# A change to a kernel

A Trainium2 kernel in Tile. Each change is traced through the code before it is run; then its result is given, and at the end why.

## The inputs

From the reference program:

~~~python
D_MODEL = 1024
BATCH = 1
SEQ = 256
DEPTH = 1
CONV_WIDTH = 512
CONV_KERNEL = 31
N_HEADS = 8
QK_NOPE_DIM = 64
QK_ROPE_DIM = 32
V_HEAD_DIM = 64
Q_LORA_RANK = 384
KV_LORA_RANK = 256
ROPE_THETA = 10000.0
Q_BLOCK = 128
QK_HEAD_DIM = QK_NOPE_DIM + QK_ROPE_DIM
MLA_WIDTH = N_HEADS * V_HEAD_DIM
D_FF = 2816
FFN_KERNEL = 3
N_BRANCHES = 2
NORM_EPS = 1e-6
IN_SPLITS = (2 * CONV_WIDTH, Q_LORA_RANK, KV_LORA_RANK, QK_ROPE_DIM, N_BRANCHES * D_MODEL)
D_IN = 2 * CONV_WIDTH + Q_LORA_RANK + KV_LORA_RANK + QK_ROPE_DIM + N_BRANCHES * D_MODEL
DEPTH_2 = 2
CHUNK = 64
RMS_EPS = 1e-6
POOL_WINDOWS = (2, 4, 8, 16)
N_POOL_GROUPS = len(POOL_WINDOWS)
POOL_WIDTH = D_MODEL // 2
POOL_GROUP = POOL_WIDTH // N_POOL_GROUPS
CONV_CH = D_MODEL // 2
CONV_K = 3
MIX_IN0 = POOL_WIDTH + 3 * CONV_CH
HEAD_DIM = 64
N_Q_HEADS = D_MODEL // HEAD_DIM
N_KV_HEADS = 2
Q_PER_KV = N_Q_HEADS // N_KV_HEADS
WINDOW = 128
WINDOW_CHUNKS = -(-WINDOW // CHUNK)
N_BUCKETS = 32
MAX_DISTANCE = 128
def setup_inputs(seed=0):
    out = dict(first_inputs(seed))
    for name, value in second_inputs(seed + 1).items():
        if name != "x":
            out[name + "_2"] = value
    return out
def setup_inputs(seed=0):
    import zlib
    import numpy as np
    out = dict(_drawn_inputs(seed))
    spreads = {}
    factors = {'conv_ln_b': 2.702,
     'q_norm_g': 8.0,
     'kv_norm_g': 3.246,
     'ev_norm_ffn_2': 3.09,
     'od_norm_mix_2': 3.952,
     'od_sinks_2': 64.0,
     'od_b_o_2': 10.242,
     'od_norm_ffn_2': 2.67,
     'final_norm_2': 23.222,
     'od_b_qkv_2': 3.76}
    for name, (base, spread) in spreads.items():
        noise = np.random.default_rng([zlib.crc32(name.encode()), seed]).standard_normal(out[name].shape)
        drawn = base * np.exp(spread * noise) if base else spread * noise
        out[name] = __import__('jax').numpy.asarray(drawn.astype(out[name].dtype))
    for name, factor in factors.items():
        out[name] = (out[name] * factor).astype(out[name].dtype)
    return out
~~~

## The kernel

This version passes the check below. Parts that the changes do not touch are left out, as marked.

~~~python
import math
from collections import deque
from contextlib import ExitStack
import numpy as np
import concourse.bass as bass
import concourse.bacc as bacc
import concourse.tile as tile
from concourse import mybir
from concourse.bass_utils import run_bass_kernel_spmd
F32 = mybir.dt.float32
F32R = mybir.dt.float32r
I32 = mybir.dt.int32
AF = mybir.ActivationFunctionType
ALU = mybir.AluOpType
AX = mybir.AxisListType
PSUM = bass.MemoryType.PSUM
T = 256
D = 1024
KD = 8
FF = 2816
KF = 22
FE = 3584
NE = 8
H1 = 8
EPS = 1e-6
BAND = 384
TWO_PI = 6.283185307179586
# ... lines 28 to 30 left out
NCAP = 128
EARLY = 0
MANUAL = False
N_MORE = 5
LEAD0 = 8
LEAD1 = 13
N_HALF = 5
AHEAD = 3
NBG = 5
PG = 8
HASTE = 300
CONV_FIRST = 15
BRIEF = {"hl", "bias", "xqh", "xql", "K", "Q", "gate", "V", "P", "cy", "csq"}
PLAIN = {("conv_in", 0), ("conv_in", 1)} | {("gates", i) for i in range(PG)}
N_MM = 5
N_RAW = 6
N_PAIR = 26
def _tiles(w, cols, k0=0, kn=None):
    kt = w.shape[0] // 128
    kn = kt if kn is None else kn
    v = w.reshape(kt, 128, w.shape[1])[k0:k0 + kn][:, :, cols]
    return np.ascontiguousarray(v.transpose(1, 0, 2)).reshape(128, -1)
def _span(a, n):
    return np.arange(a, a + n)
def _perm_heads():
    return np.concatenate([np.concatenate([_span(64 * i, 64), _span(64 * (8 + i), 64)]) for i in range(8)])
def _dense_chunks():
    out = []
    def full(name, tag, k, starts, n=256):
        for s in starts:
            out.append((name, tag, _span(s, n), 0, k))
# ... lines 62 to 69 left out
    full("w_in", "gates", 8, [1696 + 256 * i for i in range(EARLY)])
    for half in range(2):
        cols = []
        for h in range(4 * half, 4 * half + 4):
            b = 96 * h
            cols += [_span(b, 96), _span(b + 80, 16), _span(b + 64, 16)]
        out.append(("w_uq", "uq", np.concatenate(cols), 0, 3))
    kn = np.concatenate([_span(128 * h, 64) for h in range(8)])
    vn = kn + 64
    out.append(("w_ukv", "ukv", np.concatenate([kn, vn]), 0, 2))
    full("w_in", "gates", 8, [1696 + 256 * i for i in range(EARLY, 8)])
    full("w_conv_out", "conv_out", 4, [0, 512], 512)
# ... lines 82 to 85 left out
    def down(name, tag):
        for c in range(4):
            for k0, kn in ((0, 8), (8, 8), (16, 6)):
                out.append((name, tag, _span(256 * c, 256), k0, kn))
    down("w_ffn_down", "down1")
    full("ev_w_in_2", "ev_in", 8, [0, 256, 1024, 1536, 1280, 1792, 512, 768])
# ... lines 92 to 102 left out
CHUNKS = _dense_chunks()
SIZES = [len(c[2]) * c[4] for c in CHUNKS]
STARTS = np.concatenate([[0], np.cumsum(SIZES)]).astype(np.int64) * 128
_VECS = [
# ... lines 107 to 109 left out
    ("ev_conv_w_2", 12), ("ev_norm_ffn_2", 8), ("od_norm_mix_2", 8), ("b_q", 8), ("b_kv", 2),
    ("od_b_o_2", 8), ("od_norm_ffn_2", 8), ("od_router_2", 64), ("trig", 3), ("count", 64),
]
POFF = {}
NP = 0
# ... lines 115 to 117 left out
def _vec(a):
    a = np.asarray(a)
    a = a.reshape(-1, a.shape[-1])
    r, c = a.shape
    return np.ascontiguousarray(a.reshape(r, c // 128, 128).transpose(2, 1, 0)).reshape(128, -1)
def _trig_columns():
    inv = (1.0 / (np.float32(10000.0) ** (np.arange(0, 32, 2, dtype=np.float32) / np.float32(32)))).astype(np.float32)
    p = np.arange(128)
    freq = inv[p % 16]
    turn = np.where(p < 96, 0.25, np.where(p < 112, 0.5, 0.0)).astype(np.float32)
    phase = (turn.astype(np.float64) * TWO_PI).astype(np.float32)
    return np.stack([freq, turn, phase], 1).astype(np.float32)
def _counts():
    t = np.arange(16, dtype=np.float32) + 1
    rows = [np.float32(1.0) / np.minimum(t, np.float32(w)) for w in (2, 4, 8, 16)]
    return np.broadcast_to(np.concatenate(rows).astype(np.float32), (128, 64))
def _buckets():
    nb, ex = 16, 8
    rel = np.arange(BAND) - 255
    n = np.abs(rel)
    nf = np.maximum(n, 1).astype(np.float32)
    large = ex + (np.log(nf / np.float32(ex)) / np.float32(math.log(128 / ex)) * np.float32(nb - ex)).astype(np.int32)
    large = np.minimum(large, nb - 1)
    b = np.where(rel > 0, nb, 0) + np.where(n < ex, n, large)
    return (np.arange(32)[:, None] == b[None, :]).astype(np.float32)
def _at(j, part):
    if part == 4:
        return 6 * j + 8 if j < 6 else 40
    return part + (6 * j - 2 if j else 0)
def _square_consts():
    i = np.eye(128, dtype=np.float32)
    u = np.triu(np.ones((128, 128), np.float32), 1)
    j = np.broadcast_to(np.arange(128, dtype=np.float32), (128, 128))
    return np.concatenate([i, u, j], 1)
def _layout(a):
# ... lines 153 to 156 left out
    wd = np.empty(int(STARTS[-1]), np.float32)
    for (name, _, cols, k0, kn), s, z in zip(CHUNKS, STARTS, SIZES):
        wd[s:s + 128 * z] = _tiles(g[name], cols, k0, kn).reshape(-1)
    o = np.ascontiguousarray(g["od_w_o_2"][_perm_heads()])
    for i, c in enumerate(CHUNKS):
        if c[1] == "od_out":
            wd[STARTS[i]:STARTS[i + 1]] = _tiles(o, c[2]).reshape(-1)
    we = np.empty((NE, 42, 128, 2048), np.float32)
    for n, base in (("od_exp_gate_2", 0), ("od_exp_up_2", 2)):
        w = g[n].reshape(NE, 2, 4, 128, 7, 512).transpose(0, 4, 1, 3, 2, 5).reshape(NE, 7, 2, 128, 2048)
        for j in range(7):
            we[:, _at(j, base):_at(j, base) + 2] = w[:, j]
    w = g["od_exp_down_2"].reshape(NE, 7, 2, 2, 128, 1024).transpose(0, 1, 2, 4, 3, 5).reshape(NE, 7, 2, 128, 2048)
    for j in range(7):
        we[:, _at(j, 4):_at(j, 4) + 2] = w[:, j]
    g["b_q"] = g["od_b_qkv_2"][:1024][_perm_heads()]
    g["b_kv"] = g["od_b_qkv_2"][1024:]
    g["trig"], g["count"] = _trig_columns(), _counts()
    g["od_router_2"] = np.ascontiguousarray(g["od_router_2"].T)
    pv = np.empty((128, NP), np.float32)
    for n, (s, c) in POFF.items():
        pv[:, s:s + c] = g[n] if n in ("trig", "count") else _vec(g[n])
    return {
        "x_t": np.ascontiguousarray(g["x"][0].reshape(T, 8, 128).transpose(2, 1, 0)).reshape(128, 2048),
# ... lines 181 to 184 left out
        "sinks": g["od_sinks_2"].reshape(1, 16),
        "final": g["final_norm_2"].reshape(1, D),
    }
class Stream:
    def __init__(self, k, srcs, plain):
        self.k, self.srcs, self.plain, self.wide, self.lead = k, srcs, plain, None, LEAD0
        self.loaded = self.split = self.used = 0
        self.halves = [(i, q) for i, (_, n) in enumerate(srcs) for q in range(1 if i in plain else -(-n // 1024))]
        self.raw, self.parts = {}, {}
    def load(self, upto):
        nc = self.k.nc
        while self.loaded < min(upto, len(self.srcs)):
            i = self.loaded
            ap, n = self.srcs[i]
            more = self.wide is not None and (i - self.wide) % (N_RAW + N_MORE) < N_MORE
            t = (self.k.more if more else self.k.raw).tile([128, 2048], F32, name="raw")
            nc.sync.dma_start(t[:, :n], ap)
            self.raw[i] = t
            self.loaded += 1
    def halve(self):
        nc = self.k.nc
        i, q = self.halves[self.split]
        self.split += 1
        self.load(i + 1)
        t, n = self.raw[i], self.srcs[i][1]
        if i in self.plain:
            self.parts[i] = [(t, None, n)]
            return
        n = min(1024, n - 1024 * q)
        hi = self.k.whi.tile([128, 1024], F32R, name="whi")
        lo = self.k.wlo.tile([128, 1024], F32R, name="wlo")
        v = t[:, 1024 * q:1024 * q + n]
        nc.scalar.activation(hi[:, :n], v, AF.Copy)
        nc.vector.tensor_sub(lo[:, :n], v, hi[:, :n].bitcast(F32))
        self.parts.setdefault(i, []).append((hi, lo, n))
    def next(self, kn):
        i = self.used
        self.load(i + self.lead)
        while self.split < len(self.halves) and (self.halves[self.split][0] <= i or self.ahead(i) < AHEAD):
            self.halve()
        self.used += 1
        cols = self.srcs[i][1] // kn
        out = []
        for hi, lo, n in self.parts.pop(i):
            out += [(hi[:, c:c + cols], lo if lo is None else lo[:, c:c + cols]) for c in range(0, n, cols)]
        return out
    def ahead(self, i):
        return sum(len(v) for j, v in self.parts.items() if j > i)
class Act:
    def __init__(self, tiles):
        self.p = tiles
    def __getitem__(self, i):
        return self.p[i // 2][:, i % 2]
class Body:
    def __init__(self, tc, ctx, aps, dbg=None, stop=None):
        self.tc, self.nc, self.ctx, self.a, self.dbg_aps, self.stop = tc, tc.nc, ctx, aps, dbg or {}, stop
        self.bg = deque()
    def dbg(self, name, act, n=128):
        if name in self.dbg_aps:
            for i, t in enumerate(act.p):
                t = t if t.dtype == F32 else t.bitcast(F32)
                self.nc.gpsimd.dma_start(self.dbg_aps[name][:n, 2 * i:2 * i + 2], t[:n])
    def par(self, name, i=0, n=1):
        s, _ = POFF[name]
        return self.vecs[:, s + i:s + i + n]
    def pair(self, name, dt=F32, shape=(128, 2, 256)):
        return (self.bp if name in BRIEF and self.bp else self.pp).tile(list(shape), dt, name=name, tag="pair")
    def act(self, name, n, dt=F32):
        return Act([self.pair(name, dt) for _ in range(n // 2)])
    def parts(self, name, n=8):
        return self.act(name + "h", n, F32R), self.act(name + "l", n, F32R)
    def row(self, name, shape=(128, 256), dt=F32):
        return self.rp.tile(list(shape), dt, name=name, tag="row")
    def small(self, name, n):
        return self.sm.tile([128, n], F32, name=name, tag=f"s{n}")
    def bank(self, shape=(128, 2, 256), name="mm", bufs=N_MM):
        return self.ps.tile(list(shape), F32, name=name, bufs=bufs)
    def aux(self, shape=(128, 2, 256)):
        return self.bank(shape, "aux", 8 - N_MM)
    def run_bg(self, n=1):
        for _ in range(n):
            while self.bg:
                g = self.bg[0]
                if next(g, "end") == "end":
                    self.bg.popleft()
                    continue
                self.bg.rotate(-1)
                break
    def drain_bg(self):
        while self.bg:
            self.run_bg()
    def mm(self, out, a, b, start, stop):
        self.nc.tensor.matmul(out, a, b, start=start, stop=stop, skip_group_check=True)
    def next(self, kn):
        self.w = self.st.next(kn)
    def mm3(self, ps, kn, nf, x, k0=0, first=True, last=True, c0=0):
        for k, (hi, lo) in enumerate(self.w):
            xh, xl = (None, None) if lo is None else (x[0][k0 + k], x[1][k0 + k])
            for f in range(nf):
                cs = slice(c0 + 128 * f, c0 + 128 * f + 128)
                if lo is None:
                    self.mm(ps[:, f], hi[:, cs], x[2][k0 + k], first and k == 0 and f == 0, last and k == kn - 1)
                    continue
                self.mm(ps[:, f], hi[:, cs], xh, first and k == 0 and f == 0, False)
                self.mm(ps[:, f], hi[:, cs], xl, False, False)
                self.mm(ps[:, f], lo[:, cs], xh, False, last and k == kn - 1)
    def dense(self, x, kn=8, c0=0, new=True, k0=0):
        if new:
            self.next(kn)
        ps = self.bank()
        self.mm3(ps, kn, 2, x, k0, c0=c0)
        return ps
    def halve(self, h, l, src, scale=None):
        nc = self.nc
        if scale is None:
            nc.scalar.activation(h, src, AF.Copy)
            nc.vector.tensor_sub(l, src, h.bitcast(F32))
        else:
            nc.scalar.activation(h, src, AF.Identity, scale=scale)
            nc.vector.scalar_tensor_tensor(l, src, scale, h.bitcast(F32), op0=ALU.mult, op1=ALU.subtract)
    def halve_scaled(self, dst, j, src, name):
        for f in range(2):
            self.halve(dst[0][2 * j + f], dst[1][2 * j + f], src[:, f], self.par(name, 2 * j + f))
    def stat(self):
        return {"acc": self.pair("acc"), "n": 0}
    def stat_add(self, s, v):
        nc = self.nc
        if s["n"] == 0:
            nc.scalar.activation(s["acc"], v, AF.Square)
        else:
            sq = self.pair("sq")
            nc.scalar.activation(sq, v, AF.Square)
            nc.vector.tensor_add(s["acc"], s["acc"], sq)
        s["n"] += 1
    def total(self, tiles):
        ps = self.aux()
        for i, t in enumerate(tiles):
            self.mm(ps[:, 0], self.ones, t, i == 0, i == len(tiles) - 1)
        return ps[:, 0]
    def inv_rms(self, name, ps, n):
        r = self.row(name)
        self.nc.scalar.activation(r, ps, AF.Sqrt, scale=1.0 / n, bias=self.eps)
        self.nc.vector.reciprocal(r, r)
        return r
    def stat_rms(self, name, s, n=D):
        return self.inv_rms(name, self.total([s["acc"][:, 0], s["acc"][:, 1]]), n)
    def both(self, t):
        return t[:, None, :].to_broadcast([128, 2, 256])
    def body(self):
        tc, nc, ctx, a = self.tc, self.nc, self.ctx, self.a
        self.n_raw = N_RAW
        pool = lambda n, b, **kw: ctx.enter_context(tc.tile_pool(name=n, bufs=b, **kw))
        self.cp = pool("cp", 1)
        self.raw, self.whi, self.wlo = pool("rawp", self.n_raw), pool("whip", N_HALF), pool("wlop", N_HALF)
        self.sm, self.rp, self.pp = pool("sm", 8), pool("rp", 8), pool("pp", N_PAIR)
        self.brief = ExitStack()
        self.bp = self.brief.enter_context(tc.tile_pool(name="bp", bufs=4 * N_MORE))
        self.ps = pool("psp", 1, space=PSUM)
        self.dram = pool("dramp", 1, space=bass.MemoryType.DRAM)
        if MANUAL:
            ctx.enter_context(tc.manual_schedule())
        else:
            ctx.enter_context(tc.manual_schedule(engines={mybir.EngineType.SP}))
        wd, we = a["w_dense"], a["w_exp"]
        srcs = [(bass.AP(tensor=wd.tensor, offset=wd.offset + int(s), ap=[[z, 128], [1, z]]), z)
                for s, z in zip(STARTS, SIZES)]
        srcs += [(we[e, i], 2048) for e in range(NE) for i in range(42)]
        plain = {i for i, c in enumerate(CHUNKS) if (c[1], sum(d[1] == c[1] for d in CHUNKS[:i])) in PLAIN}
        self.st = Stream(self, srcs, plain)
        self.x = self.act("x", 8)
        self.vecs = self.cp.tile([128, NP], F32, name="vecs")
        nc.scalar.dma_start(self.vecs, a["vecs"])
        for i in range(4):
            nc.sync.dma_start(self.x.p[i], a["x_t"][:, 512 * i:512 * i + 512].rearrange("p (k t) -> p k t", t=T))
        self.sq = self.cp.tile([128, 384], F32, name="squares")
        nc.gpsimd.dma_start(self.sq, a["squares"])
        self.ident, self.upper, self.iota = (self.sq[:, 128 * i:128 * i + 128] for i in range(3))
        self.ones = self.cp.tile([128, 128], F32, name="ones")
        nc.vector.memset(self.ones, 1.0)
        self.eps = self.cp.tile([128, 1], F32, name="eps")
        nc.vector.memset(self.eps, EPS)
        self.st.load(3)
        self.identr = self.cp.tile([128, 128], F32R, name="identr")
        self.first_norm()
        for f in (self.block1, self.ffn1, self.even, self.ffn2, self.odd, self.moe):
            f()
            if self.stop == f.__name__:
                return
    def first_norm(self):
# ... lines 374 to 376 left out
        for f in range(8):
            nc.scalar.activation(xg[f], self.x[f], AF.Identity, scale=self.par("norm1_g", f))
        for p in self.x.p:
            self.stat_add(s, p)
# ... lines 381 to 389 left out
    def trig(self):
# ... lines 391 to 395 left out
        nc.vector.tensor_copy(n, pi)
        nc.vector.tensor_scalar(ang, n, self.par("trig", 0), None, op0=ALU.mult)
        nc.vector.tensor_scalar(n, ang, 1.0 / TWO_PI, self.par("trig", 1), op0=ALU.mult, op1=ALU.add)
        nc.vector.tensor_scalar(n, n, 12582912.0, None, op0=ALU.add)
        nc.vector.tensor_scalar(n, n, -12582912.0, None, op0=ALU.add)
        for c in (C1, C2, C3):
            nc.vector.scalar_tensor_tensor(ang, n, -c, ang, op0=ALU.mult, op1=ALU.add)
        nc.vector.tensor_scalar(ang, ang, self.par("trig", 2), None, op0=ALU.add)
        nc.vector.tensor_scalar(ang, ang, -3.1415925, 3.1415925, op0=ALU.max, op1=ALU.min)
        nc.scalar.activation(ang, ang, AF.Sin)
    def block1(self):
        nc = self.nc
        u = self.cp.tile([128, 4, 286], F32, name="wide")
# ... lines 409 to 411 left out
        for i in range(2):
            x = self.xn if i else self.xg
            val, gate, z = self.dense(x), self.dense(x), self.pair("z")
            y = u[:, 2 * i:2 * i + 2, 15:271]
# ... lines 416 to 423 left out
        for i in range(3):
            p = self.dense(self.xn)
            if i < 2:
                nc.scalar.activation(lat.p[i], p, AF.Copy)
            else:
                nc.scalar.activation(lat[4], p[:, 0], AF.Copy)
                nc.vector.tensor_mul(t[64:96, 0], p[64:96, 1], self.tg[64:96])
                nc.vector.tensor_mul(t[64:96, 1], p[96:, 1], self.tg[96:])
# ... lines 432 to 437 left out
        for name, a, b, n in (("q", 0, 3, 384), ("kv", 3, 5, 256)):
            sq = self.act("lsq", 4)
            for k in range(a, b):
                nc.scalar.activation(sq[k - a], lat[k], AF.Square)
            r = self.inv_rms("lr", self.total([sq[k] for k in range(b - a)]), n)
            for k in range(a, b):
                nc.vector.scalar_tensor_tensor(lat[k], lat[k], self.par(name + "_norm_g", k - a), r,
                                               op0=ALU.mult, op1=ALU.mult)
                self.halve(lp[0][k], lp[1][k], lat[k])
        gates = self.act("gate", 16)
        self.gate_i = 0
        def gate():
            p = self.dense(self.xn)
            nc.scalar.activation(gates.p[self.gate_i], p, AF.Copy)
            self.gate_i += 1
            self.run_bg(NBG)
        for _ in range(EARLY):
            gate()
        cb = self.both(self.tg)
        for half in range(2):
            for j in range(2):
                p = self.dense(lp, 3, c0=256 * j, new=j == 0)
                q = self.Q.p[2 * half + j]
                nc.scalar.activation(q[:64], p[:64], AF.Copy)
                t, t2 = self.pair("rt"), self.pair("rt2")
                nc.vector.tensor_mul(t[64:96], p[64:96], cb[64:96])
# ... lines 464 to 466 left out
        for j in range(2):
            p = self.dense(lp, 2, c0=256 * j, new=j == 0, k0=3)
            for f in range(2):
                k = self.K.p[2 * j + f]
                nc.scalar.activation(k[:64, 0], p[:64, f], AF.Copy)
                nc.vector.tensor_copy(k[:64, 1], p[64:, f])
        V = []
# ... lines 474 to 488 left out
        for _ in range(CONV_FIRST):
# ... lines 490 to 492 left out
        for _ in range(EARLY, 8):
# ... lines 494 to 515 left out
    def project(self, y, gname, bias=None):
        s, xn = self.stat(), self.parts("xn")
        for j in range(4):
            self.residual(j, self.dense(y), s, xn, gname, bias)
        self.rstd, self.xn = self.stat_rms("rstd", s), xn
    def residual(self, j, ps, s, xn, gname, bias=None):
        nc = self.nc
        x = self.x.p[j]
        if bias is None:
            nc.vector.tensor_add(x, ps, x)
        else:
            for f in range(2):
                nc.vector.scalar_tensor_tensor(x[:, f], ps[:, f], self.par(bias, 2 * j + f), x[:, f],
                                               op0=ALU.add, op1=ALU.add)
        self.stat_add(s, x)
        if xn is not None:
            self.halve_scaled(xn, j, x, gname)
# ... lines 533 to 549 left out
        sq = self.act("csq", 4)
# ... lines 551 to 563 left out
    def mla(self, V, o):
        nc = self.nc
        scale = 96.0 ** -0.5
        P, PT = {}, {}
# ... lines 568 to 583 left out
        def turn(h):
            ps = self.aux()
            for k in range(2):
                for q in range(2):
                    nc.tensor.transpose(ps[:, k, 128 * q:128 * q + 128], P[h][:, q, 128 * k:128 * k + 128], self.ident)
            t = self.pair("PT")
            nc.scalar.activation(t, ps, AF.Copy)
            PT[h] = t
# ... lines 592 to 608 left out
    def ffn_mul(self, g, u):
        h, l = self.pair("hh", F32R), self.pair("hl", F32R)
        self.nc.vector.tensor_mul(g, g, u)
        self.halve(h, l, g)
        self.hid[0].p.append(h)
        self.hid[1].p.append(l)
    def down(self, done):
        for j in range(4):
            ps = self.bank()
            for k0, kn in ((0, 8), (8, 8), (16, 6)):
                self.next(kn)
                self.mm3(ps, kn, 2, self.hid, k0, k0 == 0, k0 == 16)
            done(j, ps)
# ... lines 622 to 645 left out
        def done(j, ps):
            self.residual(j, ps, s, None, None)
            for f in (2 * j, 2 * j + 1):
                nc.scalar.activation(x2[f], self.x[f], AF.Identity, scale=self.par("norm_f_g", f))
            self.halve_scaled(xn, j, x2.p[j], "ev_norm_mix_2")
            self.stat_add(s2, x2.p[j])
# ... lines 652 to 662 left out
    def even(self):
# ... lines 664 to 669 left out
        ping = [self.cp.tile([128, 272], F32, name=f"ping{i}") for i in range(2)]
# ... lines 671 to 686 left out
                nc.vector.tensor_mul(t[:, :16], d[:, 16:32], self.par("count", 16 * g, 16))
# ... lines 688 to 695 left out
        cs = []
# ... lines 697 to 734 left out
    def bias_table(self):
        nc = self.nc
        oh, rb = self.pair("buckets", shape=(32, BAND)), self.row("relb", (32, 16))
        nc.gpsimd.dma_start(oh, self.a["buckets"])
        nc.gpsimd.dma_start(rb, self.a["rel_bias"])
        ps = self.aux((128, BAND))
        self.mm(ps[:16], rb, oh, True, True)
        t = self.pair("band", shape=(16, BAND))
        nc.scalar.activation(t, ps[:16], AF.Copy)
        self.skew = self.dram.tile([16, 128 * BAND], F32, name="skew")
        nc.gpsimd.dma_start(self.skew.rearrange("h (q r) -> h q r", q=128),
                            t[:, None, :].to_broadcast([16, 128, BAND]))
    def bias_load(self):
        nc = self.nc
        self.bias = Act([self.pair("bias") for _ in range(8)])
        for i, t in enumerate(self.bias.p):
            src = bass.AP(tensor=self.skew.tensor, offset=self.skew.offset + 2 * i * 128 * BAND + 127,
                          ap=[[BAND - 1, 128], [128 * BAND, 2], [1, 256]])
            nc.gpsimd.dma_start(t, src)
            nc.gpsimd.memset(t[:64, :, 192:], -1e30)
            nc.gpsimd.memset(t[64:, :, :64], -1e30)
    def odd(self):
# ... lines 757 to 770 left out
        V = self.row("V2", (128, 2, 128))
# ... lines 772 to 775 left out
        live = []
        def step():
            for g in live[::-1]:
                if next(g, "end") == "end":
                    live.remove(g)
        for j in range(4):
# ... lines 782 to 786 left out
            for i in (2 * j, 2 * j + 1):
                live.append(stages[i])
                step()
        while live:
            step()
        self.brief.close()
        self.bp = None
        self.more = ctx.enter_context(self.tc.tile_pool(name="more", bufs=N_MORE, reuse_waits="tile"))
        self.st.wide, self.st.lead = self.st.loaded, LEAD1
        s = self.stat()
        self.x0 = [[self.pair("x0", shape=(128, 512)) for _ in range(2)] for _ in range(2)]
        self.xt = [[self.pair("xt", shape=(128, 512)) for _ in range(2)] for _ in range(2)]
        self.low = self.small("low", 8)
        nc.vector.tensor_scalar(self.low, self.iota[:, :NE], -8.0, None, op0=ALU.add)
        lg = self.aux((128, 2, 8))
        self.ex = {}
        for j in range(4):
            ps = self.dense(o)
            with self.tc.high_priority(offset=HASTE):
                x = self.x.p[j]
                for f in range(2):
                    nc.vector.scalar_tensor_tensor(x[:, f], ps[:, f], self.par("od_b_o_2", 2 * j + f), x[:, f],
                                                   op0=ALU.add, op1=ALU.add)
                for f in range(2):
                    for b in range(2):
# ... lines 812 to 816 left out
                if j == 3:
                    place = self.rank(lg)
                cs = slice(256 * (j % 2), 256 * (j % 2) + 256)
                for b in range(2):
                    nc.scalar.activation(self.x0[b][j // 2][:, cs], ps[:, b], AF.Copy)
                if j == 3:
                    place()
                    S = self.slots(0)
                    xe = self.feats(0, S)
# ... lines 826 to 830 left out
    def attend(self, i, kv, V, o):
        nc = self.nc
        s1, s0 = self.pair("s1"), self.row("s0", (128, 2, 128))
        for g in range(2):
            h, r = 8 * g + i, slice(64 * g, 64 * g + 64)
            ps = self.aux((128, BAND))
            self.mm(ps[:, :256], self.Q[i][r, 128:], kv[r, 0], True, True)
            self.mm(ps[:, 256:], self.Q[i][r, :128], kv[r, 0, :128], True, True)
            nc.vector.scalar_tensor_tensor(s1[:, g], ps[:, :256], 0.125, self.bias[h], op0=ALU.mult, op1=ALU.add)
            nc.vector.scalar_tensor_tensor(s0[:, g], ps[:, 256:], 0.125, self.bias[h][:, 128:], op0=ALU.mult, op1=ALU.add)
        m = self.small("m", 16)
        mx, nm, sm, se = (m[:, 4 * n:4 * n + 4].rearrange("p (b g) -> p b g", b=2) for n in range(4))
        sink = self.sinks[:, None, i::8].to_broadcast([128, 2, 2])
        nc.vector.tensor_reduce(mx[:, 0], s0, axis=AX.X, op=ALU.max)
        nc.vector.tensor_reduce(mx[:, 1], s1, axis=AX.X, op=ALU.max)
        nc.vector.tensor_tensor(mx, mx, sink, op=ALU.max)
        nc.vector.tensor_scalar(nm, mx, -1.0, None, op0=ALU.mult)
        nc.vector.tensor_tensor(se, sink, mx, op=ALU.subtract)
        for b, s in ((0, s0), (1, s1)):
            for g in range(2):
                nc.scalar.activation(s[:, g], s[:, g], AF.Exp, bias=nm[:, b, g:g + 1], accum_out=sm[:, b, g:g + 1])
        nc.scalar.activation(se, se, AF.Exp)
        nc.vector.tensor_add(sm, sm, se)
        nc.vector.reciprocal(sm, sm)
        for b, s in ((0, s0), (1, s1)):
            for g in range(2):
                nc.vector.tensor_scalar(s[:, g], s[:, g], sm[:, b, g:g + 1], None, op0=ALU.mult)
        yield
        pt = []
        for g in range(2):
            ps = self.aux((128, BAND))
            for n, t in enumerate((s0[:, g], s1[:, g, :128], s1[:, g, 128:])):
                nc.tensor.transpose(ps[:, 128 * n:128 * n + 128], t, self.ident)
            pt.append(self.pair("pt", shape=(128, BAND)))
            nc.scalar.activation(pt[g], ps, AF.Copy)
        yield
        ps = self.aux((128, 256))
        for g in range(2):
            r = slice(64 * g, 64 * g + 64)
            self.mm(ps[r], V[:, 0, r], pt[g][:, :256], True, False)
            self.mm(ps[r, 128:], V[:, 1, r], pt[g][:, 256:], False, True)
        self.halve(o[0][i], o[1][i], ps)
    def rank(self, lg):
        nc = self.nc
        sm = lambda n: self.cp.tile([128, 2, NE], F32, name=n)
        l, c, sel = sm("l"), sm("c"), sm("sel")
        oh1, oh2 = self.oh = sm("oh1"), sm("oh2")
        m = self.tops = self.cp.tile([128, 5, 2], F32, name="tops")
        up = lambda t: t[:, :, None].to_broadcast([128, 2, NE])
        io = self.iota[:, None, :NE].to_broadcast([128, 2, NE])
        low = self.low[:, None, :].to_broadcast([128, 2, NE])
        nc.vector.tensor_copy(l, lg)
        def top(oh, mx, at):
            nc.vector.tensor_reduce(mx, l, axis=AX.X, op=ALU.max)
            nc.vector.tensor_tensor(c, l, up(mx), op=ALU.is_equal)
            nc.vector.scalar_tensor_tensor(c, c, -8.0, io, op0=ALU.mult, op1=ALU.add)
            nc.vector.tensor_reduce(at, c, axis=AX.X, op=ALU.min)
            nc.vector.tensor_tensor(oh, low, up(at), op=ALU.is_equal)
        top(oh1, m[:, 0], m[:, 2])
        nc.vector.scalar_tensor_tensor(l, oh1, -3e38, l, op0=ALU.mult, op1=ALU.add)
        top(oh2, m[:, 1], m[:, 2])
        nc.vector.tensor_add(sel, oh1, oh2)
        pc = self.aux((128, 3, NE))
        self.mm(pc[:, 0], self.upper, sel[:, 0], True, True)
        self.mm(pc[:, 1], self.upper, sel[:, 1], True, False)
        self.mm(pc[:, 1], self.ones, sel[:, 0], False, True)
        self.place = sm("place")
        def place():
            nc.vector.scalar_tensor_tensor(self.place, pc[:, :2], 1.0, sel, op0=ALU.add, op1=ALU.mult)
            nc.vector.tensor_scalar(self.place, self.place, -1.0, None, op0=ALU.add)
            self.sel = sel
        return place
    def weigh(self, s):
        nc = self.nc
        oh1, oh2 = self.oh
        m = self.tops
        up = lambda t: t[:, :, None].to_broadcast([128, 2, NE])
        ps = self.aux((128, 2, 2))
        for b in range(2):
            for f in range(2):
                self.mm(ps[:, b], s["acc"][:, f, 128 * b:128 * b + 128], self.ones[:, :2], f == 0, f == 1)
        rs = self.small("rs", 2)
        nc.scalar.activation(rs, ps[:, :, 0], AF.Sqrt, scale=1.0 / D, bias=self.eps)
        nc.vector.reciprocal(rs, rs)
        w1, w2 = m[:, 3], m[:, 4]
        nc.vector.tensor_sub(m[:, 2], m[:, 1], m[:, 0])
        nc.vector.tensor_mul(m[:, 2], m[:, 2], rs)
        nc.scalar.activation(w2, m[:, 2], AF.Exp)
        nc.vector.tensor_scalar(w1, w2, 1.0, None, op0=ALU.add)
        nc.vector.reciprocal(w1, w1)
        nc.vector.tensor_mul(w2, w2, w1)
        self.scal = self.cp.tile([128, 2, NE, 2], F32, name="scal")
# ... lines 923 to 926 left out
    def slots(self, e):
        S = self.row("S", (128, 2, NCAP))
        for b in range(2):
            self.nc.vector.tensor_scalar(S[:, b], self.iota, self.place[:, b, e:e + 1], None, op0=ALU.is_equal)
        return S
    def weights(self, e, S, xe):
        nc = self.nc
        S_t = self.row("St", (128, T), F32R)
        ps = self.aux((128, 258))
        for b in range(2):
            self.mm(ps[:, 256:], S[:, b], self.scal[:, b, e], b == 0, b == 1)
        for b in range(2):
            nc.tensor.transpose(ps[:, 128 * b:128 * b + 128], S[:, b], self.ident)
        cs = self.small("cs", 2)
        nc.vector.tensor_copy(cs, ps[:, 256:])
        nc.scalar.activation(S_t, ps[:, :256], AF.Copy)
        self.ex[e] = {"St": S_t, "cw": cs[:, 0:1], "rs": cs[:, 1:2], "x": xe}
    def feats(self, e, S):
        xe = [[self.pair("xe" + n, F32R, (128, 4, NCAP)) for _ in range(2)] for n in "hl"]
        for i in range(4):
            ps = self.aux((128, 2, NCAP))
            h, ks = i // 2, (2 * i % 4, 2 * i % 4 + 1)
            for k in ks:
                for b in range(2):
                    self.mm(ps[:, k % 2], self.x0[b][h][:, 128 * k:128 * k + 128], S[:, b], b == 0, b == 1)
            for k in ks:
                self.halve(xe[0][h][:, k], xe[1][h][:, k], ps[:, k % 2], self.par("od_norm_ffn_2", 4 * h + k))
        return xe
    def gather(self, e):
        S = self.slots(e)
        yield
        xe = self.feats(e, S)
        yield
        self.weights(e, S, xe)
    def wide_mm(self, ps, x):
        for h in range(2):
            self.next(4)
            for k, (hi, lo) in enumerate(self.w):
                xh, xl = x[0][h][:, k], x[1][h][:, k]
                self.mm(ps, xh, hi, h + k == 0, False)
                self.mm(ps, xl, hi, False, False)
                self.mm(ps, xh, lo, False, h + k == 4)
    def expert(self, e, before):
        nc = self.nc
        x = self.ex[e]
        out = [self.bank((128, 512)) for _ in range(2)]
        def turn(h):
            ps = self.aux((128, 4, NCAP))
            for k in range(4):
                nc.tensor.transpose(ps[:, k], h[:, 128 * k:128 * k + 128], self.ident)
            t = [self.pair("ht" + n, F32R, (128, 4, NCAP)) for n in "hl"]
            self.halve(t[0], t[1], ps)
            return t
        def down(j, t):
            for n in range(2):
                self.next(2)
                for c in range(2):
                    for k, (hi, lo) in enumerate(self.w):
                        f = 2 * n + k
                        hh, hl, cs = t[0][:, f], t[1][:, f], slice(512 * c, 512 * c + 512)
                        self.mm(out[c], hh, hi[:, cs], j + f == 0, False)
                        self.mm(out[c], hl, hi[:, cs], False, False)
                        self.mm(out[c], hh, lo[:, cs], False, j == 6 and f == 3)
        h = None
        for j in range(8):
            if j < 7:
                g = self.bank((128, 512))
                self.wide_mm(g, x["x"])
            if j == 0:
                before()
            if h is not None:
                t = turn(h)
            if j < 7:
                u = self.bank((128, 512))
                self.wide_mm(u, x["x"])
                h = self.pair("h", shape=(128, 512))
                nc.scalar.activation(h, g, AF.Silu, scale=x["rs"])
                nc.vector.scalar_tensor_tensor(h, u, x["rs"], h, op0=ALU.mult, op1=ALU.mult)
            if j:
                down(j - 1, t)
            self.run_bg()
        o = []
        for c in range(2):
            o.append([self.pair("o" + n, F32R, (128, 512)) for n in "hl"])
            self.halve(o[c][0], o[c][1], out[c], x["cw"])
        return x["St"], o, e == 0
    def scatter(self, S_t, o, first):
        for b in range(2):
            for c in range(2):
                ps = self.aux((128, 512))
                st = S_t[:, 128 * b:128 * b + 128]
                self.mm(ps, st, o[c][0], True, False)
                self.mm(ps, st, o[c][1], False, True)
                self.nc.vector.tensor_add(self.xt[b][c], ps, (self.x0 if first else self.xt)[b][c])
    def overflow(self):
        tc, nc = self.tc, self.nc
        pc = self.aux((128, NE))
        for b in range(2):
            self.mm(pc, self.ones, self.sel[:, b], b == 0, b == 1)
        most, top = self.small("most", 1), self.cp.tile([128, 1], I32, name="topi")
        nc.vector.tensor_reduce(most, pc, axis=AX.X, op=ALU.max)
        nc.vector.tensor_copy(top, most)
        late = self.cp.tile([128, 2, NE], F32, name="late")
        nc.vector.tensor_scalar(late, self.place, -float(NCAP), None, op0=ALU.add)
        n = nc.values_load(top[0:1, 0:1], min_val=0, max_val=T, skip_runtime_bounds_check_because="a count of tokens")
        with tc.If(n > NCAP):
            for e in range(NE):
                self.late_expert(e, late)
    def late_expert(self, e, late):
        nc = self.nc
        we = self.a["w_exp"]
        def chunk(i, k):
            t = self.raw.tile([128, 2048], F32, name="raw")
            nc.sync.dma_start(t, we[e, i])
            return t.rearrange("p (k c) -> p k c", k=k)
        S, S_t = self.row("S", (128, 2, NCAP)), self.row("St", (128, T))
        for b in range(2):
            nc.vector.tensor_scalar(S[:, b], self.iota, late[:, b, e:e + 1], None, op0=ALU.is_equal)
        ps = self.aux((128, 258))
        for b in range(2):
            nc.tensor.transpose(ps[:, 128 * b:128 * b + 128], S[:, b], self.ident)
        for b in range(2):
            self.mm(ps[:, 256:], S[:, b], self.scal[:, b, e], b == 0, b == 1)
        nc.scalar.activation(S_t, ps[:, :256], AF.Copy)
        cs = self.small("cs", 2)
        nc.vector.tensor_copy(cs, ps[:, 256:])
        xe = []
        for h in range(2):
            ps = self.aux((128, 4, NCAP))
            xe.append(self.pair("xe", shape=(128, 4, NCAP)))
            for k in range(4):
                for b in range(2):
                    self.mm(ps[:, k], self.x0[b][h][:, 128 * k:128 * k + 128], S[:, b], b == 0, b == 1)
                nc.scalar.activation(xe[h][:, k], ps[:, k], AF.Identity, scale=self.par("od_norm_ffn_2", 4 * h + k))
        ht = []
        for j in range(7):
            gu = []
            for part in range(2):
                ps = self.bank((128, 512))
                for h in range(2):
                    w = chunk(_at(j, 2 * part) + h, 4)
                    for k in range(4):
                        self.mm(ps, xe[h][:, k], w[:, k], h + k == 0, h + k == 4)
                gu.append(ps)
            t = self.pair("h", shape=(128, 512))
            nc.scalar.activation(t, gu[0], AF.Silu, scale=cs[:, 1:2])
            nc.vector.scalar_tensor_tensor(t, gu[1], cs[:, 1:2], t, op0=ALU.mult, op1=ALU.mult)
            ps = self.aux((128, 4, NCAP))
            for k in range(4):
                nc.tensor.transpose(ps[:, k], t[:, 128 * k:128 * k + 128], self.ident)
            ht.append(self.pair("ht", shape=(128, 4, NCAP)))
            nc.scalar.activation(ht[j], ps, AF.Copy)
        ps = [self.bank((128, 512)) for _ in range(2)]
        for f in range(28):
            if f % 2 == 0:
                w = chunk(_at(f // 4, 4) + f // 2 % 2, 2)
            for c in range(2):
                self.mm(ps[c], ht[f // 4][:, f % 4], w[:, f % 2, 512 * c:512 * c + 512], f == 0, f == 27)
        for c in range(2):
            o = self.pair("o", shape=(128, 512))
            nc.scalar.activation(o, ps[c], AF.Copy, scale=cs[:, 0:1])
            for b in range(2):
                py = self.aux((128, 512))
                self.mm(py, S_t[:, 128 * b:128 * b + 128], o, True, True)
                nc.vector.tensor_add(self.xt[b][c], py, self.xt[b][c])
    def moe(self):
        nc = self.nc
        last = None
        for e in range(NE):
            if e + 1 < NE:
                self.bg.append(self.gather(e + 1))
            last_out = last
            last = self.expert(e, lambda: last_out and self.scatter(*last_out))
            self.drain_bg()
        self.scatter(*last)
        self.overflow()
        fin = [self.pair("final", shape=(128, 512)) for _ in range(2)]
        for c in range(2):
            nc.gpsimd.dma_start(fin[c], self.a["final"][:, 512 * c:512 * c + 512].partition_broadcast(128)
                                .rearrange("p a t -> p (a t)"))
        ss = self.small("ss", 4)
        for b in range(2):
            for c in range(2):
                sq = self.pair("sq", shape=(128, 512))
                nc.scalar.activation(sq, self.xt[b][c], AF.Square, accum_out=ss[:, 2 * b + c:2 * b + c + 1])
        r = self.small("r", 2)
        v = ss.rearrange("p (b c) -> p b c", c=2)
        nc.vector.tensor_add(r, v[:, :, 0], v[:, :, 1])
        nc.scalar.activation(r, r, AF.Sqrt, scale=1.0 / D, bias=self.eps)
        nc.vector.reciprocal(r, r)
        for b in range(2):
            for c in range(2):
                y = self.pair("y", shape=(128, 512))
                nc.vector.scalar_tensor_tensor(y, self.xt[b][c], r[:, b:b + 1], fin[c], op0=ALU.mult, op1=ALU.mult)
                nc.sync.dma_start(self.a["out"][0, 128 * b:128 * b + 128, 512 * c:512 * c + 512], y)
def _program(tc, aps, dbg=None, stop=None):
    with ExitStack() as ctx:
        Body(tc, ctx, aps, dbg, stop).body()
def kernel(**inputs):
    arrays = _layout(inputs)
    nc = bacc.Bacc("TRN2", target_bir_lowering=False, num_devices=1)
    aps = {n: nc.dram_tensor(n, v.shape, mybir.dt.from_np(v.dtype), kind="ExternalInput").ap()
           for n, v in arrays.items()}
    aps["out"] = nc.dram_tensor("out", (1, T, D), F32, kind="ExternalOutput").ap()
    with tile.TileContext(nc) as tc:
        _program(tc, aps)
    r = run_bass_kernel_spmd(nc, [arrays], core_ids=[0])
    return r.results[0]["out"]
~~~

## The check

Each version is built for the chip and then run in the instruction-level simulator with its race detector on. The run must end, and the outputs must be finite and agree with the reference within bounds. A version can fail by a data race, a semaphore race, a deadlock, NaN or inf, wrong values, a read of memory that it has not written, or a refusal by the build. The simulator fills memory that was never written with NaN and refuses most reads of bytes that still belong to an earlier tile. Tile gives a tile its slot at its first write; tiles of one tag take their slots in the order in which the code first writes them, while other ready work may be reordered; a deadlock over slots is found when the kernel is built. The race detector takes semaphore waits and drains, with what follows from them, as order. Queue order serves between TensorE's matmuls and transposes, except in the row-tile case below; on another engine it does not order a compute instruction's write after an earlier compute instruction's read, whatever the distance. It also counts as data races, when nothing orders them, two engines on one PSUM bank and 32-partition quadrant, reads included; two matmuls from different row tiles of one tiling mode into one bank and quadrant; and two Pool instructions in which different Q7 cores both read or both write the same 16 partitions, the cores being counted from each operand's start partition. A wait on an engine's compute instruction covers its earlier compute instructions. Most reads of SBUF or PSUM bytes last written under another tensor's name are refused, padding included.

## Change 1, to the kernel above

~~~diff
--- before.py
+++ after.py
@@ -217,10 +217,10 @@
         nc.scalar.activation(hi[:, :n], v, AF.Copy)
         nc.vector.tensor_sub(lo[:, :n], v, hi[:, :n].bitcast(F32))
         self.parts.setdefault(i, []).append((hi, lo, n))
-    def next(self, kn):
+    def next(self, kn, held=0):
         i = self.used
         self.load(i + self.lead)
-        while self.split < len(self.halves) and (self.halves[self.split][0] <= i or self.ahead(i) < AHEAD):
+        while self.split < len(self.halves) and (self.halves[self.split][0] <= i or self.ahead(i) < min(AHEAD, N_HALF - 2 - held)):
             self.halve()
         self.used += 1
         cols = self.srcs[i][1] // kn
@@ -275,8 +275,8 @@
             self.run_bg()
     def mm(self, out, a, b, start, stop):
         self.nc.tensor.matmul(out, a, b, start=start, stop=stop, skip_group_check=True)
-    def next(self, kn):
-        self.w = self.st.next(kn)
+    def next(self, kn, held=0):
+        self.w = self.st.next(kn, held)
     def mm3(self, ps, kn, nf, x, k0=0, first=True, last=True, c0=0):
         for k, (hi, lo) in enumerate(self.w):
             xh, xl = (None, None) if lo is None else (x[0][k0 + k], x[1][k0 + k])
@@ -978,15 +978,23 @@
             self.halve(t[0], t[1], ps)
             return t
         def down(j, t):
+            ws = []
             for n in range(2):
-                self.next(2)
+                self.next(2, 2 * n if j == 6 else 0)
+                ws += self.w
+                if j < 6:
+                    for c in range(2):
+                        half(j, t, ws, c, (2 * n, 2 * n + 1))
+            if j == 6:
                 for c in range(2):
-                    for k, (hi, lo) in enumerate(self.w):
-                        f = 2 * n + k
-                        hh, hl, cs = t[0][:, f], t[1][:, f], slice(512 * c, 512 * c + 512)
-                        self.mm(out[c], hh, hi[:, cs], j + f == 0, False)
-                        self.mm(out[c], hl, hi[:, cs], False, False)
-                        self.mm(out[c], hh, lo[:, cs], False, j == 6 and f == 3)
+                    half(j, t, ws, c, range(4))
+        def half(j, t, ws, c, fs):
+            cs = slice(512 * c, 512 * c + 512)
+            for f in fs:
+                hh, hl, (hi, lo) = t[0][:, f], t[1][:, f], ws[f]
+                self.mm(out[c], hh, hi[:, cs], j + f == 0, False)
+                self.mm(out[c], hl, hi[:, cs], False, False)
+                self.mm(out[c], hh, lo[:, cs], False, j == 6 and f == 3)
         h = None
         for j in range(8):
             if j < 7:
@@ -1010,28 +1018,31 @@
             o.append([self.pair("o" + n, F32R, (128, 512)) for n in "hl"])
             self.halve(o[c][0], o[c][1], out[c], x["cw"])
         return x["St"], o, e == 0
-    def scatter(self, S_t, o, first):
-        for b in range(2):
-            for c in range(2):
+    def scatter(self, S_t, o, first, after=lambda b, c: None):
+        for c in range(2):
+            for b in range(2):
                 ps = self.aux((128, 512))
                 st = S_t[:, 128 * b:128 * b + 128]
                 self.mm(ps, st, o[c][0], True, False)
                 self.mm(ps, st, o[c][1], False, True)
                 self.nc.vector.tensor_add(self.xt[b][c], ps, (self.x0 if first else self.xt)[b][c])
-    def overflow(self):
-        tc, nc = self.tc, self.nc
+                after(b, c)
+    def count(self):
+        nc = self.nc
         pc = self.aux((128, NE))
         for b in range(2):
             self.mm(pc, self.ones, self.sel[:, b], b == 0, b == 1)
         most, top = self.small("most", 1), self.cp.tile([128, 1], I32, name="topi")
         nc.vector.tensor_reduce(most, pc, axis=AX.X, op=ALU.max)
         nc.vector.tensor_copy(top, most)
-        late = self.cp.tile([128, 2, NE], F32, name="late")
-        nc.vector.tensor_scalar(late, self.place, -float(NCAP), None, op0=ALU.add)
-        n = nc.values_load(top[0:1, 0:1], min_val=0, max_val=T, skip_runtime_bounds_check_because="a count of tokens")
-        with tc.If(n > NCAP):
+        self.late = self.cp.tile([128, 2, NE], F32, name="late")
+        nc.vector.tensor_scalar(self.late, self.place, -float(NCAP), None, op0=ALU.add)
+        self.most = nc.values_load(top[0:1, 0:1], min_val=0, max_val=T,
+                                   skip_runtime_bounds_check_because="a count of tokens")
+    def overflow(self):
+        with self.tc.If(self.most > NCAP):
             for e in range(NE):
-                self.late_expert(e, late)
+                self.late_expert(e, self.late)
     def late_expert(self, e, late):
         nc = self.nc
         we = self.a["w_exp"]
@@ -1095,20 +1106,26 @@
         for e in range(NE):
             if e + 1 < NE:
                 self.bg.append(self.gather(e + 1))
+            if e == 99:
+                self.count()
             last_out = last
             last = self.expert(e, lambda: last_out and self.scatter(*last_out))
             self.drain_bg()
-        self.scatter(*last)
-        self.overflow()
         fin = [self.pair("final", shape=(128, 512)) for _ in range(2)]
         for c in range(2):
             nc.gpsimd.dma_start(fin[c], self.a["final"][:, 512 * c:512 * c + 512].partition_broadcast(128)
                                 .rearrange("p a t -> p (a t)"))
-        ss = self.small("ss", 4)
+        ss, y = self.small("ss", 4), {}
+        def after(b, c):
+            sq = self.pair("sq", shape=(128, 512))
+            nc.scalar.activation(sq, self.xt[b][c], AF.Square, accum_out=ss[:, 2 * b + c:2 * b + c + 1])
+            y[b, c] = self.pair("y", shape=(128, 512))
+            nc.vector.tensor_mul(y[b, c], self.xt[b][c], fin[c])
+        self.scatter(*last)
+        self.count()
+        self.overflow()
         for b in range(2):
-            for c in range(2):
-                sq = self.pair("sq", shape=(128, 512))
-                nc.scalar.activation(sq, self.xt[b][c], AF.Square, accum_out=ss[:, 2 * b + c:2 * b + c + 1])
+            for c in range(2): after(b,c)
         r = self.small("r", 2)
         v = ss.rearrange("p (b c) -> p b c", c=2)
         nc.vector.tensor_add(r, v[:, :, 0], v[:, :, 1])
@@ -1116,9 +1133,13 @@
         nc.vector.reciprocal(r, r)
         for b in range(2):
             for c in range(2):
-                y = self.pair("y", shape=(128, 512))
-                nc.vector.scalar_tensor_tensor(y, self.xt[b][c], r[:, b:b + 1], fin[c], op0=ALU.mult, op1=ALU.mult)
-                nc.sync.dma_start(self.a["out"][0, 128 * b:128 * b + 128, 512 * c:512 * c + 512], y)
+                t = y[b, c]
+                if c:
+                    nc.scalar.activation(t, t, AF.Copy, scale=r[:, b:b + 1])
+                else:
+                    nc.vector.tensor_scalar(t, t, r[:, b:b + 1], None, op0=ALU.mult)
+                (nc.scalar if c else nc.sync).dma_start(
+                    self.a["out"][0, 128 * b:128 * b + 128, 512 * c:512 * c + 512], t)
 def _program(tc, aps, dbg=None, stop=None):
     with ExitStack() as ctx:
         Body(tc, ctx, aps, dbg, stop).body()
~~~

### Trace

1. Hunks in order.
- `Stream.next(kn, held=0)`: the lookahead bound becomes `min(AHEAD, N_HALF - 2 - held)`; touches the `whi`/`wlo` slots (5 each).
- `Body.next` forwards `held`.
- `down`/`half`: for j == 6 both chunks are fetched first, then matmuls run c-major; touches `ws`, `out[c]` ("mm" banks), `whi`/`wlo`.
- `scatter`: loops swapped to c outer, b inner; optional `after`; "aux" banks, `xt`.
- `overflow` split into `count` (`pc`, `most`, `topi`, `late`, `values_load`) and the `If`.
- `moe`: an `e == 99` branch; the `fin` DMAs move before the last scatter and the `If`; `after` writes `sq`, `ss`, `y` (tag "pair", 26 slots).
- Tail: in-place scaling of `y` on ScalarE or VectorE; stores split over the ACT and SP queues.

2. Lookahead bound. With held = 0, min(3, 5-2-0) = 3, the old value. With j == 6: n = 0 gives held 0, and n = 1 gives held 2, so min(3, 1) = 1.

3. Do the `whi`/`wlo` slots suffice at j == 6? An expert chunk has 2048 columns, so `-(-n // 1024)` = 2 halves. Let i be the first down chunk.
- Entry state: the previous call, at i-1, left 3 halves ahead: (i,0), (i,1), (i+1,0).
- n = 0: ahead(i) = 1, so (i+1,1) and (i+2,0) are split. Live halves: i has 2, i+1 has 2, i+2 has 1, total 5. These reuse slots of chunk i-1, whose matmuls (`wide_mm(g)` of j = 6, or `down(5)`) are traced earlier. In the loop, `down(6)` is called at trip j = 7, and the last fetch before it is `down(5)` at trip 6, so chunk i-1 belongs to `down(5)`.
- n = 1, index i+1: the next half is (i+2,1); i+2 <= i+1 is false; ahead = 1 < 1 is false. Nothing is split. Live stays 5 of 5.
- All matmuls on the four held halves are traced next, with no further `whi` write between them.
- The next call, at i+2: (i+2,1) is forced, then three halves ahead. They take slots of i and i+1, freed by matmuls that need only `t` and the four halves already written. No cycle forms.
- Last expert: i+1 is the final source, `self.split < len(self.halves)` ends the loop, and 4 halves are live.
Without `held`, a sixth half would wait on matmuls traced after it; `N_HALF - 2 - held` prevents that write.

4. Raw slots: `self.load(i + self.lead)` is called with the same arguments in the same order. A raw tile is freed by its halving. At n = 1 the halving of (i+2,1) and (i+3,0) is deferred by one call. The load issued at that call reaches chunk i+1+13-1 = i+13. With 6 + 5 = 11 slots in rotation it needs the slot of chunk i+2, whose last half is traced after it. That is a wait on the SP queue: is it circular? The halving of (i+2,1) needs raw i+2, loaded earlier on SP, and a `whi` slot freed by the j == 6 matmuls. Those matmuls need chunks i and i+1, also loaded earlier, and `t` from `turn`, which uses no SP instruction. Nothing that frees the slot sits behind load i+13 on SP, so the load is delayed and then proceeds. The halves needed afterwards come from i+3 onward, all ahead of i+13 in the queue. The `x`-dependent ACT work traced between them does not depend on that load either.

5. Indexing in `half`. `next(2)` gives cols = 2048 // 2 = 1024, so each half yields one (hi, lo) and `self.w` has 2 entries. `next` returns a fresh list and `ws += self.w` extends `ws` alone. After n = 0, `ws` has indices 0, 1 and fs = (0, 1); after n = 1, indices 0..3 and fs = (2, 3). `ws[f]` equals the old `self.w[k]` with f = 2n + k. `half` is defined after `down` but before the loop calls it.

6. Accumulation flags. `start` is `j + f == 0`, once per `out[c]`, on the first matmul of j = 0. The Trainium skill, "PSUM — Partial Sum Buffer", states that a first matmul clears the written-bits of its whole bank on each 32-partition quadrant it writes. `out[0]` and `out[1]` are each (128, 512) fp32, 2048 bytes, a bank apiece, so neither start disturbs the other. At j = 6 each bank receives f = 0..3 in the old order, and `stop` falls on f == 3. The sums are unchanged.

7. `scatter`. The four (b, c) updates touch disjoint `xt[b][c]` tiles; each has its own `aux` tile with start True then False. Both calls leave `after` at the no-op default. Order does not alter values.

8. `count`. `e == 99` never holds for e in 0..7. `count()` runs right after the last `scatter` and before `overflow()`, the old position of the same instructions. `self.sel` and `self.place` are written in `place()`, called in `odd` at j == 3. `self.most` and `self.late` exist before the `If`.

9. `after` placement. Does it read `xt` before late experts add to it? `self.scatter(*last)` passes three values, and the `after(b,c)` loop follows `self.overflow()`. It reads the final `xt`. All four `ss` columns (0..3) are written by `accum_out` before `tensor_add(r, ...)`. `ss = self.small("ss", 4)` is created earlier but gets its slot at that first write, after the `If`.

10. "pair" slots across the `If`. Live: `x0` 4, `xt` 4, now `fin` 2 = 10; the `self.x` tiles add at most 4. `late_expert` holds `xe` 2, `ht` up to 7, `h` 1, later `o`: 10. Total at most 24 of 26. Before the `If`, `fin` is first written after the last `o` tiles (4) in code order: 8 + 4 + 4 + 2 = 18, plus draining `xe`, `ht`, `h`. After the `If`: `xt` 4, `fin` 2, `y` 4, `sq` transient, well under 26. Lines 812-816, 826-830 and 923-926 of `odd`/`weigh` are left out; the count uses printed tiles only.

11. Tail arithmetic. y = xt·fin, then y·r, against the old (xt·r)·fin: a rounding difference only. `r[:, b:b + 1]` is a per-partition fp32 SBUF scalar, and tokens lie on partitions in `xt[b]`.

12. Operand legality. `activation(t, t, AF.Copy, scale=r[:, b:b + 1])`: the Trainium skill, "ScalarE: Activation LUTs", states that scale may be a per-partition pointer; `late_expert` builds the same form with `scale=cs[:, 0:1]`. In-place here is full overlap with identical patterns. `tensor_mul(y, xt, fin)` has both SBUF inputs starting at partition 0. A plain fp32 copy from the ACT queue is permitted by the Trainium skill, "DMA: Bandwidth & Descriptors", as HWDGE.

13. Ordering of the stores. Each `y[b, c]` is written by VectorE, rescaled, then read by a DMA; all accesses go through the tile, so Tile places the waits. The four destinations `[128b:128b+128, 512c:512c+512]` are disjoint and cover (256, 1024).

14. Weighing. No fault follows from the printed lines. The riskiest new access is holding four weight halves at j == 6 in a five-slot pool; `min(AHEAD, N_HALF - 2 - held)` caps the live count at exactly 5, and step 4 finds no cycle through SP. Second is `fin` living across the `If`, within 26 slots. A build-time slot deadlock is the residual risk. The version is expected to pass.

Verdict before the run: it passes the check (chance of passing: 85 in 100).

### Result

The version deadlocked.

~~~text
DeadlockException: Deadlock detected!
Tile xe_17046 (needed by I-17032, BassTileConditionalBlock from kernel.py::1043) is waiting for a slot of tag 'pair' of pool 'pp' (bufs=26); only 10 of that tag's slots are held (by final_16995, final_16996, x0_7883, x0_7884, x0_7885, x0_7886, xt_7887, xt_7888, xt_7889, xt_7890), but this control-flow block can't start until as many are free as its body uses.
If the tiles on a line above must be live at the same time, raise bufs= for their tag or give some of them another tag.
  line 1152, in kernel: with tile.TileContext(nc) as tc:
~~~

## Trying a fix

The message says the `tc.If` body cannot start: its first `xe` waits for tag 'pair', of which ten of 26 slots are held: four `x0`, four `xt`, two `final`. The block wants enough slots free at once, at its entry, so step 10's count of live tiles does not decide. Sixteen free are too few; the old order, with eight held and eighteen free, passed. The change writes `fin` before `overflow()` and reads it in `after`, behind the `If`; its line `fin = [self.pair("final", ...` is therefore the fault. A repair must keep `fin` out of tags the body uses. Loading it after `overflow()` would lose the early load; `self.more` has five 8 KiB slots, whose chunks are all halved by then, and `late_expert` takes chunks only from `self.raw`.

~~~diff
--- before.py
+++ after.py
@@ -1112,5 +1112,6 @@
             last = self.expert(e, lambda: last_out and self.scatter(*last_out))
             self.drain_bg()
-        fin = [self.pair("final", shape=(128, 512)) for _ in range(2)]
+        final = self.more.tile([128, 1024], F32, name="raw")
+        fin = [final[:, 512 * c:512 * c + 512] for c in range(2)]
         for c in range(2):
             nc.gpsimd.dma_start(fin[c], self.a["final"][:, 512 * c:512 * c + 512].partition_broadcast(128)
~~~

Across the `If` only eight 'pair' slots stay held, as in the passing kernel, and no body tag loses a slot. `final` needs no added space: 4 KiB fits an 8 KiB slot. Its first write follows every `load`, and the slot it takes is freed by halvings traced earlier. Both 512-column halves are written before `after` reads them. The remaining risk is a fault hidden behind the deadlock, in the new tail or at j == 6; neither shows one. Chance of passing: 87 in 100.

The patched version passed the check.

The run confirms that, with `fin` out of "pair", the block starts and the kept c-major order, the `held` limit and the new tail pass; the patched version was not run on a chip. The patch cures the fault for the check and takes back no part of the change. It gives up some freedom: the `fin` load must wait until the chunk in the "raw" slot of `self.more` that it takes has been halved. No other printed place needs mending. The try's sentence that a repair must keep `fin` out of tags the body uses is too strict: loading it after `overflow()`, as before the change, leaves it in "pair", and the message also offers a higher `bufs=`, though how many slots would do, and whether memory has room for them, is not shown.

## Why change 1 failed

A `tc.If` body is a discrete unit: the build starts it only once enough slots of each tag that the body uses are free at its entry. The rule comes from the message. A tile written before the block and last read in it or after it lowers the number free at the entry. Before the change, `fin` was first written after `self.overflow()`, so it held nothing at the entry; the two passing builds show that eighteen free slots suffice.

On a chip. The build stops while the instructions are being ordered, so no program exists and nothing reaches a chip.

The trace in hindsight. Step 10 looked at the right place and closed it wrongly: "Total at most 24 of 26." It assumed, unchecked, that the body of an `If` takes and returns slots one by one like straight code, so it compared a count of live tiles with the pool.

The printed code offered a warning: one `late_expert` call alone makes 2 `xe`, 7 `h`, 7 `ht` and 2 `o`, 18 "pair" tiles, and the margin known to build was the one before the move. How the builder arrives at the body's demand is not shown; 17 or 18 fits the failing and the passing builds. The 4 slots allowed for `self.x` were not held at the block. Step 14 repeated "within 26 slots" and ranked this second. The patched version bears out steps 3 and 4, on the weight halves and the SP queue, as far as the check goes.

To carry over. When a change makes one more tile live at the entry of a `tc.If`, under a tag that the body uses, or makes the body use more tiles of a tag, recount the free slots of that tag at the entry. Compare them above all with the margin of the version that built, not with a hand count of the smallest live set. What one pass of the body's loop allocates under that tag is only a guide, since the way the builder counts the demand is not shown.
